# A change to a kernel

A Trainium2 kernel in raw Bass. Each change is traced through the code before it is run; then its result is given, and at the end why.

## The inputs

From the reference program:

~~~python
D_MODEL = 1024
BATCH = 1
SEQ = 256
DEPTH = 2
GRID_W = 64
CTX_LEN = 256
N_MIXERS = 2
MIXER_ATTN = 0
MIXER_POOL = 1
N_HEADS = 8
HEAD_DIM = 64
V_DIM = 2 * HEAD_DIM
QK_WIDTH = N_HEADS * 2 * HEAD_DIM
V_WIDTH = N_HEADS * V_DIM
ROPE_BASE = 10000.0
ROPE_PAIRS_PER_AXIS = HEAD_DIM // 4
POOL_WINDOWS = (2, 4, 8, 16)
N_POOL_GROUPS = len(POOL_WINDOWS)
POOL_GROUP = D_MODEL // N_POOL_GROUPS
D_FF = -(-8 * D_MODEL // (3 * 256)) * 256
Q_BLOCK = 128
ALPHA = (2.0 * DEPTH) ** 0.25
BETA = (8.0 * DEPTH) ** -0.25
LN_EPS = 1e-5
N_MOD = 6
N_ATTN_LAYERS = (DEPTH + 1) // 2
N_POOL_LAYERS = DEPTH // 2
DEPTH_2 = 1
NORM_EPS = 1e-6
REL_BUCKETS = 32
REL_MAX_DIST = 2048
A_HEADS = 8
A_IDX_HEADS = 4
A_IDX_DIM = 64
A_TOPK_MAX = 256
B_HEADS = 8
B_KV_HEADS = 2
B_GROUP = B_HEADS // B_KV_HEADS
B_CMP_LEN = 32
B_CMP_STRIDE = 16
B_SEL_LEN = 64
B_SEL_TOPK_MAX = 16
B_WINDOW = 512
B_Q_BLOCK = 64
C_GROUPS = ((128, 1), (512, 4), (2048, 16))
C_HEADS_PER_GROUP = 4
C_PAD = 2048
def setup_inputs(seed=0):
    out = dict(first_inputs(seed))
    for name, value in second_inputs(seed + 1).items():
        if name != "x":
            out[name + "_2"] = value
    return out
def setup_inputs(seed=0):
    import zlib
    import numpy as np
    out = dict(_drawn_inputs(seed))
    spreads = {}
    factors = {'b_mod': 4.26,
     'attn_lambda': 8.0,
     'attn_subln_g': 22.889,
     'pool_scale': 20.444,
     'qk_norm_g_2': 3.462}
    for name, (base, spread) in spreads.items():
        noise = np.random.default_rng([zlib.crc32(name.encode()), seed]).standard_normal(out[name].shape)
        drawn = base * np.exp(spread * noise) if base else spread * noise
        out[name] = jnp.asarray(drawn.astype(out[name].dtype))
    for name, factor in factors.items():
        out[name] = (out[name] * factor).astype(out[name].dtype)
    return out
~~~

## The kernel

This version passes the check below. Parts that the changes do not touch are left out, as marked.

~~~python
from contextlib import ExitStack
import numpy as np
import concourse.bass as bass
from concourse import mybir
F32 = mybir.dt.float32
F32R = mybir.dt.float32r
ALU = mybir.AluOpType
ACT = mybir.ActivationFunctionType
AX = mybir.AxisListType.X
P = 128
SEQ = 256
TT = SEQ // P
D = 1024
KC = D // P
NB = 512
PK = 4
HEADS = 8
HD = 64
# ... lines 19 to 22 left out
LAM_INIT = 0.8 - 0.6
# ... lines 24 to 32 left out
BQ, BKC, BVC, BKS, BVS, BKW, BVW, BG = 964, 1476, 1604, 1732, 1860, 1988, 2116, 2244
# ... lines 34 to 39 left out
N_CMP = (SEQ - CMP_LEN) // CMP_STRIDE + 1
C_GROUPS = ((128, 1), (512, 4), (2048, 16))
BUCKETS, MAX_DIST = 32, 2048
REL_HEADS = 28
SROW = 384
# ... lines 45 to 66 left out
def shape_constants():
# ... lines 68 to 81 left out
    table = np.concatenate([np.eye(P), rope_cos, causal, cmp_mask], axis=1).astype(np.float32)
# ... lines 83 to 105 left out
def w_panels(a):
    out = []
    def add(key, w, kg, chunks, lo, hi, at=None):
        at = kg * PK if at is None else at
        src = w[at * P:(at + chunks) * P, lo:hi].rearrange("(c p) n -> p c n", p=P)
# ... lines 111 to 118 left out
        for kg, (lo, hi) in enumerate(OUT_GROUPS):
# ... lines 120 to 124 left out
    for nb, kg in QKV_ORDER:
        add(("qkv", nb, kg), a["attn_w_qkv"][0], kg, PK, nb * NB, nb * NB + NB)
    for kg in range(2):
# ... lines 128 to 134 left out
        for kg in range(2):
# ... lines 136 to 140 left out
    for kind, nb, br, kg in DENSE:
        key = dense_key(kind, nb, br) + (kg,)
# ... lines 143 to 149 left out
    for kg in range(2):
# ... lines 151 to 154 left out
def build(nc, a, out, scratch):
    panels = w_panels(a)
    panel_at = {key: i for i, (key, *_) in enumerate(panels)}
    with ExitStack() as ctx:
        def sb(name, cols, parts=P):
            return ctx.enter_context(nc.sbuf_tensor(name, [parts, cols], F32))
        def sem(name):
            return ctx.enter_context(nc.semaphore(name))
        def v3(ap, a_):
            return ap.rearrange("p (a b) -> p a b", a=a_)
        def parts(name, cols_, stack=ctx):
            return [stack.enter_context(nc.sbuf_tensor(f"{name}_{x}", [P, cols_], F32R)) for x in ("hi", "lo")]
        with ExitStack() as shared:
            ring_lo = [shared.enter_context(nc.sbuf_tensor(f"ring_lo{i}", [P, PK * NB], F32R)) for i in range(RING)]
        ring = [sb(f"ring{i}", PK * NB) for i in range(RING)]
        w_hi_buf = [ctx.enter_context(nc.sbuf_tensor(f"w_hi{i}", [P, PK * NB], F32R)) for i in range(PARTS)]
        with ExitStack() as shared:
            ff_parts = parts("ff", FC * SEQ, shared)
            shared.enter_context(nc.sbuf_tensor("between", [P, 12288 - 2 * FC * SEQ], F32))
            hc_lo = shared.enter_context(nc.sbuf_tensor("hc_lo", [P, KC * 2 * SEQ], F32R))
        with ExitStack() as shared:
            shared.enter_context(nc.sbuf_tensor("under_features", [P, TT * ZW], F32))
# ... lines 177 to 182 left out
        x_tok = sb("x_tok", TT * D)[:].rearrange("p (t n) -> p t n", t=TT)
        y_tok = sb("y_tok", TT * D)[:].rearrange("p (t n) -> p t n", t=TT)
        table = sb("table", P + TT * 2 * HD + SEQ + TT * N_CMP)
        ident = table[:, 0:P]
        rope_cos = table[:, P:P + SEQ]
        causal = table[:, P + 4 * HD:P + 4 * HD + SEQ]
        cmp_mask = v3(table[:, P + 4 * HD + SEQ:], TT)
# ... lines 190 to 194 left out
        cs_in = v3(sb("cs_in", 16)[:], 2)
        cs = sb("cs", 46)
        modacc_raw = sb("modacc", MODS * NB)
        modacc = v3(modacc_raw[:], MODS)
        tmp = v3(sb("tmp", 2 * NB)[:], 2)
        small = sb("small", 368)
        ln_cols = v3(sb("ln_cols", 8 * KC)[:], 8)
# ... lines 202 to 205 left out
        srow = sb("srow", SROW, REL_HEADS)
        posT = sb("posT", 32)
        lam = sb("lam", 8)
# ... lines 209 to 225 left out
        prob = [aux[:, 9216 + NB * i:9216 + NB * i + NB] for i in range(6)] + \
               [big[:, 10240 + NB * i:10240 + NB * i + NB] for i in range(2)]
        aT = v3(y_tok[:, 1, :], 2)
        o_rows = [y_tok[:, 0, 0:NB], y_tok[:, 0, NB:2 * NB], big[:, 11264:11264 + NB], aT[:, 0, :]]
        z = v3(big[:, 0:TT * ZW], TT)
        ft = v3(big[:, TT * ZW:TT * ZW + 28 * SEQ], 28)
        bias = v3(aux[:, 0:REL_HEADS * SEQ], REL_HEADS)
        masked_bias = [v3(aux[:, 8 * SEQ:8 * SEQ + 8 * P], 8), v3(aux[:, 12 * SEQ:20 * SEQ], 8)]
        kdup = aux[:, 7168:9728].rearrange("p (t b n) -> p t b n", t=TT, b=10)
        y_flat = y_tok.rearrange("p t n -> p (t n)")
        lbuf = [aux[:, 9216:9216 + SLOT], aux[:, 9216 + SLOT:9216 + 2 * SLOT], y_flat[:, 0:SLOT]]
        lbuf_a = [lbuf[0][:, 0:NB], lbuf[1][:, 0:NB], lbuf[0][:, NB:2 * NB]]
        gated_part = [lbuf[0][:, 2 * NB:3 * NB], lbuf[1][:, NB:2 * NB]]
# ... lines 239 to 241 left out
        pT = [aux[:, 7680 + NB * i:7680 + NB * i + NB] for i in range(3)] + \
             [modacc_raw[:, NB:2 * NB], y_flat[:, SLOT:SLOT + NB]]
        z_sq = v3(aux[:, 11264:12288], TT)
        rel = v3(aux[:, 10240:10240 + 4 * SEQ], 4)
        v_spread = modacc_raw[:, 0:NB].rearrange("p (g h n) -> p g h n", g=2, h=4)
# ... lines 247 to 251 left out
        cmp_k = srow[0:N_CMP, :]
# ... lines 253 to 255 left out
        pcT = v3(table[:, P:P + 2 * P], 2)
        colsrc, possrc, oh_sb, rm_sb, rel_sb = (
            big[0:N_COLS, 0:P], big[0:32, 128:256], big[0:32, 256:640], big[0:REL_HEADS, 640:1024],
            big[0:32, 1024:1024 + REL_HEADS])
        lam_in = v3(big[:, 1100:1356], 4)
        lnsrc = big[0:8 * KC, 1356:1356 + P]
        banks_raw = ctx.enter_context(nc.psum_tensor("bank", [P, 8 * NB], F32))
        psum = [banks_raw[:, NB * i:NB * i + NB] for i in range(8)]
        filled = [sem(f"bank_filled{i}") for i in range(8)]
        emptied = [sem(f"bank_emptied{i}") for i in range(8)]
        w_landed = [sem(f"w_landed{i}") for i in range(RING)]
        w_used = sem("w_used")
        w_hi, w_lo, w_lo_mix, h_hi = sem("w_hi_by_act"), sem("w_lo_by_dve"), sem("mix_lo_by_pool"), sem("h_hi_done")
        odd_whole = sem("odd_chunks_whole")
        w_hi_first = sem("w_hi_first_by_dve")
# ... lines 271 to 276 stand in the diff
        lam_sum, lam_exp, gates_done = sem("lam_sum"), sem("lam_exp"), sem("gates_done")
        pair_hi = sem("pair_out_hi")
        rows_landed, poolm_landed, psc_landed = sem("rows_landed"), sem("pool_m_landed"), sem("pscale_landed")
        srow_done, srow_stored, bias_landed = sem("srow_done"), sem("srow_stored"), sem("bias_landed")
        consts_done, csil_done = sem("consts_done"), sem("csil_done")
        dve_step = sem("dve_step")
        rope_done, x_done, g1_used, g2_used, ln_used = (
            sem("rope_done"), sem("x_done"), sem("g1_used"), sem("g2_used"), sem("ln_rows_used"))
        var_done, rstd_done = sem("var_done"), sem("rstd_done")
        nmax_done, probs_done, o_done = sem("nmax_done"), sem("probs_done"), sem("o_done")
        sq_done, x_gained, mix_done = sem("sq_done"), sem("x_gained"), sem("mix_done")
        x_second = sem("x_second_tile")
        ssq_done, y_centred, xn_first = sem("x_squares_done"), sem("y_centred_by_act"), sem("xn_first_tile")
        mean_done = sem("first_tile_mean")
        xn_done, dup_done, k_normed = sem("xn_done"), sem("dup_done"), sem("k_normed")
        z_sq_used = sem("z_squares_used")
        xc_done, ckd_done = sem("xc_done"), sem("ckd_done")
        rel_used, l_done, exp2_done, p_done = (
            sem("rel_used"), sem("logits_done"), sem("exp2_done"), sem("p_done"))
        cmp_l_done, cmp_exp_done, cmp_p_done, spread_done, v_spread_done = (
            sem("cmp_logits_done"), sem("cmp_exp_done"), sem("cmp_p_done"), sem("spread_done"), sem("v_spread_done"))
        out_stored = sem("out_stored")
        n1 = 48 * DEPTH
        small_loads = [
# ... lines 301 to 308 left out
            (rm_sb, a["const_rowmask"]),
# ... lines 310 to 314 left out
        block = ctx.enter_context(nc.Block())
        uses, where = [0] * 8, {}
        POOLS = {"gemm": (0, 1, 2, 3, 4, 5), "misc": (6, 7), "z": (0, 1, 2, 3), "side": (4, 5, 6, 7), "unit": (0, 1, 4, 5, 6), "mix": (2, 3), "O2": (7,),
                 "unitA": (1, 4, 0), "mixA": (5, 6, 2, 3), "cmp": (6, 7, 7), "mixed": (0, 1, 4, 7),
                 "dense": (0, 1, 2, 3), "pre": (4, 5, 6, 7), "score": (4, 5, 6, 7), "out": (4, 5)}
# ... lines 320 to 324 left out
        def result(eng, key):
            b, n = where[key]
            eng.wait_ge(filled[b], n)
            return psum[b]
        def empties(ins, key):
            ins.then_inc(emptied[where[key][0]], 1)
        def wait_emptied(eng, key):
            b, n = where[key]
            eng.wait_ge(emptied[b], n)
# ... lines 334 to 341 left out
        def raw_panel(i):
            _, _, chunks, width = panels[i]
            return ring[i % RING][:, 0:chunks * width].rearrange("p (c n) -> p c n", c=chunks)
        def panel_part(i, x):
            _, _, chunks, width = panels[i]
            buf = ring_lo[i % RING] if x else w_hi_buf[ordinal[i] % PARTS]
            return buf[:, 0:chunks * width].rearrange("p (c n) -> p c n", c=chunks)
        def wait_landed(eng, i):
            eng.wait_ge(w_landed[i % RING], 16 * landings(i))
        def wait_hi_free(eng, i):
            if ordinal[i] >= PARTS:
                eng.wait_ge(*done[split_panels[ordinal[i] - PARTS]])
        def high_parts(i):
# ... lines 355 to 361 stand in the diff
            eng.wait_ge(w_hi, high_parts(i) - 1)
        def wait_lo(eng, i):
            if lo_by_pool[i]:
                eng.wait_ge(w_lo_mix, by_pool[i])
            else:
                eng.wait_ge(w_lo, by_dve[i])
        def splitter(one):
            nxt = [0]
            def split_to(i):
                while nxt[0] <= min(i, len(panels) - 1):
                    if nxt[0] in ordinal:
                        one(nxt[0])
                    nxt[0] += 1
# ... lines 375 to 387 left out
        def mod_first_panel(eng, n):
            if n >= MODS:
                result(eng, ("modrow", n - MODS))
            e = FIRST[n]
            eng.dma_start(modring[n % MODS], a["w_mod"][0, :, e * NB:(e + 1) * NB]
                          .rearrange("(p j) n -> p j n", j=KC)).then_inc(mod_landed[n % MODS], 16)
        def mod_half_panel(eng, m):
            if m < MODS:
                result(eng, ("modrow", N_FIRST - MODS + m))
            else:
                eng.wait_ge(mod_acc, m - MODS + 1)
            l, comp = divmod(COMPS[m // 2], 6)
            j0 = (m % 2) * (KC // 2)
            rows = a["w_mod"][l, :, comp * D:(comp + 1) * D].rearrange("(p j) n -> p j n", j=KC)
            eng.dma_start(modhalf[m % MODS], rows[:, j0:j0 + KC // 2, :]).then_inc(mod_landed[m % MODS], 16)
        def mod_is_row(comp):
            return comp in (2, 5, 8, 11)
# ... lines 405 to 411 stand in the diff
        def probs_turned(u):
            return aT[:, u % 2, :] if u < 10 else prob[(u - 2) % 8]
        NMIN, SUM0, SUM1, MIXED, HEAD = 176, 128, 144, 160, 184
# ... lines 415 to 419 left out
        pieces = [panel + (tt,) for panel in DENSE for tt in range(TT)]
# ... lines 421 to 423 left out
        def dense_panel(piece):
            kind, nb, br, kg, tt = piece
            return panel_at[dense_key(kind, nb, br) + (kg,)]
# ... lines 427 to 483 left out
        def _(pe):
            released = [0]
            next_panel = [0]
# ... lines 487 to 496 left out
            def panel(key, low=True):
                i = panel_at[key]
                assert i == next_panel[0], key
                next_panel[0] += 1
                if i not in ordinal:
                    wait_landed(pe, i)
                    return [raw_panel(i)]
                wait_hi(pe, i)
                if low:
                    wait_lo(pe, i)
                return [panel_part(i, 0), panel_part(i, 1)]
# ... lines 508 to 514 left out
            def sweeps(stage, key, chunks, inputs):
                for wx, hx in ((0, 0), (1, 0), (0, 1)):
                    if wx:
                        wait_lo(pe, panel_at[key])
# ... lines 519 to 553 left out
            def gemm_by_tile(stage, lhs, groups, inputs, sums={}, pool="gemm", early=None):
                last = groups[-1][1] - 1
                for kg, (lo, hi) in enumerate(groups):
                    final = hi - 1 == last
                    both = (stage, 1, kg) not in panel_at
                    for nb in range(2):
                        by_sweeps = stage == "w_out" and nb == 0
                        if nb == 0 or not both:
                            w = panel((stage, nb, kg), not by_sweeps)
                        cut = slice(nb * NB, nb * NB + NB) if both else slice(0, NB)
# ... lines 564 to 586 left out
                        if early is not None and (kg, nb) == (0, 0):
# ... lines 588 to 590 left out
            def keep_busy(pool, n):
# ... lines 592 to 594 left out
                for _ in range(n):
                    mm(psum[b][:, 0:P], ident, ident, True, True)
            def transposes(key, sources, pool="gemm"):
                bank = take(key, pool)
                for i, src in enumerate(sources):
                    ins = nc.tensor.transpose(bank[0:src.shape[1], i * P:i * P + src.shape[0]], src,
                                              ident[0:src.shape[0], 0:src.shape[0]])
                fills(ins, key)
            def mod_rows_first(n, pool):
                pe.wait_ge(mod_landed[n % MODS], 16 * (n // MODS + 1))
                bank = take(("modrow", n), pool)
                for j in range(KC):
                    q = 32 * (j % 4)
                    ins = mm(bank[q:q + 32, :], cs[:, 2 * j:2 * j + 32], modring[n % MODS][:, j, :], j < 4, j >= 4)
                fills(ins, ("modrow", n))
# ... lines 610 to 615 left out
            def mod_sums(comp):
                pe.wait_ge(mod_acc, 2 * turn_of[comp] + 2)
                if mod_is_row(comp):
                    for half in range(2):
                        bank = take(("mod", comp, half), "misc")
                        fills(mm(bank[:, :], ones[:, :], modacc[:, half, :], True, True), ("mod", comp, half))
                else:
                    bank = take(("mod", comp, 0), "misc")
# ... lines 624 to 626 left out
            def x_transposes_by_tile(stage, version, pools, idle):
                keep_busy(*idle)
                for tt in range(TT):
                    for ch in range(KC):
# ... lines 631 to 636 left out
                        ins = nc.tensor.transpose(part[:, tt * P:(tt + 1) * P], y_tok[:, tt, ch * P:(ch + 1) * P], ident)
# ... lines 638 to 641 left out
            def ffn(name):
                for nb in range(FNB):
                    banks = [take((name, "g", nb)), take((name, "u", nb))]
                    for kg in range(2):
                        w = panel((name + "_in", nb, kg), nb > 0)
# ... lines 647 to 669 left out
                                    fills(ins, (name, "gu"[half], nb))
                        release((name + "_in", nb, kg), ins, (name, "u", nb) if kg == 1 else None)
                    if (name, nb) in COMP_AT:
# ... lines 673 to 695 stand in the diff
            def keys(hg, kg, j):
                key, h = ("qkv", 2 + hg, kg), 4 * hg + j
                if j == 0:
                    held["k"] = panel(key)
# ... lines 700 to 703 left out
                    ins = product(bank, [x[:, c, j * P:(j + 1) * P] for x in held["k"]],
                                  [x[:, kg * PK + c, :] for x in hcT], kg == 0 and c == 0, kg == 1 and c == PK - 1)
                if kg == 1:
# ... lines 707 to 713 stand in the diff
                    if kg == 0:
                        take(("Q", 2 * hg + pr), "out" if hg == 0 else "dense")
                    bank = psum[where[("Q", 2 * hg + pr)][0]]
                    for s in range(2):
                        j = 2 * pr + s
                        for c in range(PK):
# ... lines 720 to 725 stand in the diff
                        between()
                release(key, ins, ("Q", 2 * hg + 1) if kg == 1 else None)
            def vals(hg, kg, tt):
                key = ("qkv", 4 + hg, kg)
                if tt == 0:
                    held["v"] = panel(key)
# ... lines 732 to 741 left out
            def swap_keys(pr):
# ... lines 743 to 745 left out
                fills(mm(v3(take(("swapK", pr), "misc"), 2), swap, kT[:, 2 * pr:2 * pr + 2, SEQ:], True, True), ("swapK", pr))
            def swap_queries(pr):
                wait_emptied(pe, ("Q", pr))
                fills(mm(v3(take(("swapQ", pr), "misc"), 2), swap, qT[:, 2 * pr:2 * pr + 2, :], True, True), ("swapQ", pr))
            def scores(u):
# ... lines 751 to 753 left out
                for m in range(2):
                    rows = slice(m * HD, (m + 1) * HD)
                    fills(mm(take(("S", u, m), "score"), qT[rows, h, qt * P:(qt + 1) * P], kT[rows, h, :],
                             True, True), ("S", u, m))
            def turn_probs(u):
                pe.wait_ge(probs_done, u + 1)
                transposes(("PT", u), [prob[u % 8][:, kb * P:(kb + 1) * P] for kb in range(4)], "misc")
# ... lines 761 to 773 left out
                    fills(ins, ("O", u // 4))
            def late_columns():
                for n in (2, 3):
# ... lines 777 to 795 stand in the diff
                                     (x, y, c) == (0, 0, 0), False)
                release(key, ins)
            def late_keys():
                key = ("qkv", 2, 1)
                w = panel(key)
# ... lines 801 to 805 left out
                        if c == PK - 1:
                            fills(ins, ("K", h))
                release(key, ins, ("K", 3))
# ... lines 809 to 817 stand in the diff
                swap_keys(1)
            def second_keys_and_queries():
                for i in range(8):
# ... lines 821 to 831 left out
                queries(1, 0)
# ... lines 833 to 836 left out
                queries(1, 1)
# ... lines 838 to 862 left out
            def wo_by_sweeps(kg, tts):
                key = ("wo", 0, kg)
                w = held["o", 0] = panel(key, False)
                for wx, hx in ((0, 0), (1, 0), (0, 1)):
                    if wx:
                        wait_lo(pe, panel_at[key])
# ... lines 869 to 882 left out
            def wo(nb, kg, tt):
                if tt == 0:
                    held["o", nb] = panel(("wo", nb, kg))
# ... lines 886 to 912 left out
            o_transposes(1, "misc")
# ... lines 914 to 917 left out
            x_transposes_by_tile("ffn0_h", 0, ("out", "misc"), ("misc", 10))
            ffn("ffn0")
            keep_busy("misc", 4)
            pe.wait_ge(poolm_landed, 16)
            for kt in range(TT):
                for ch in range(KC):
                    if ch % PK == 0:
                        pe.wait_ge(xn_done if kt else xn_first, 3 + ch // PK)
                    if kt == 0:
                        take(("pl", ch), "gemm" if ch < len(POOLS["gemm"]) else "misc")
# ... lines 928 to 1139 left out
            def mixed_transposes(half):
                pe.wait_ge(mix_done, half + 1)
                for ch in range(PK * half, PK * half + PK, 2):
                    transposes(turned("mixed", ch), [y_tok[:, tt, c * P:(c + 1) * P] for c in (ch, ch + 1)
# ... lines 1144 to 1152 left out
            assert next_panel[0] == len(panels)
        @block.scalar
        def _(act):
            def split_hi(i):
# ... lines 1157 to 1160 left out
                if lo_by_pool[i]:
                    half = panels[i][2] // 2
                    for lo, hi in ((0, half), (half, 2 * half)):
                        nc.scalar.activation(panel_part(i, 0)[:, lo:hi, :], raw_panel(i)[:, lo:hi, :], ACT.Copy)\
                            .then_inc(w_hi, 1)
                else:
                    nc.scalar.activation(panel_part(i, 0), raw_panel(i), ACT.Copy).then_inc(w_hi, 1)
            split_to = splitter(split_hi)
            def highs(stage, dst, func, kw=lambda ch: {}, chunks=range(KC)):
                for lo in range(chunks[0], chunks[-1] + 1, PK):
                    for ch in range(lo, lo + PK):
                        part = turned_part(result(act, turned(stage, ch)), ch)
                        nc.scalar.activation(dst[:, ch, :], part, func, **kw(ch)).then_inc(h_hi, 1)
# ... lines 1174 to 1179 left out
            def row_load(dst, src, sem_):
                act.dma_start(dst, src.partition_broadcast(P)).then_inc(sem_, 16)
            def bias_row(dst, l, comp, sem_):
                row_load(dst, a["b_mod"][l, comp * D:(comp + 1) * D], sem_)
            def ln_load(n):
                act.wait_ge(ln_used, n)
                for i, w in enumerate(("ln_g", "ln_b")):
# ... lines 1187 to 1199 stand in the diff
            def normalise_first(n):
                centred[0] += 1
                act.wait_ge(mean_done, centred[0])
                y = y_tok[:, 0, :]
# ... lines 1204 to 1206 left out
                for half in range(2):
                    y = y_tok[:, 0, half * NB:half * NB + NB]
                    nc.scalar.activation(y, y, ACT.Copy, scale=small[:, 32:33]).then_inc(xn_first, 1)
            CONTEXT, LATENT = slice(0, SEQ), slice(SEQ, 2 * SEQ)
            def high_tokens(ch):
                bank = result(act, ("pre", ch))
# ... lines 1213 to 1223 left out
            for ch in (4, 6):
                empties(nc.scalar.activation(whole[:, ch, :], result(act, ("pre", ch))[:, :], ACT.Copy), ("pre", ch))
# ... lines 1226 to 1228 left out
            for ch in range(PK, KC):
                wait_emptied(act, ("pre", ch))
# ... lines 1231 to 1239 left out
            def value_copy(hg, tt):
                empties(nc.scalar.activation(v_tok[:, tt, hg * NB:hg * NB + NB], result(act, ("V", hg, tt))[:, :],
                                             ACT.Copy), ("V", hg, tt))
            def exps(u):
# ... lines 1244 to 1251 left out
                for m, dst in enumerate((prob[u % 8], tmp[:, u % 2, :])):
                    o = NMIN + 2 * (u % 4) + m
                    s = (SUM0, SUM1)[m] + u
                    empties(nc.scalar.activation(dst, result(act, ("S", u, m))[:, :], ACT.Exp,
# ... lines 1256 to 1267 left out
            def scores_out(hg):
                first = panel_at[("qkv", 4 + hg, 0)]
# ... lines 1270 to 1292 left out
            act.wait_ge(srow_done, 1)
            act.dma_start(scratch, srow[:, :].unsqueeze(1).broadcast_to([REL_HEADS, P, SROW])).then_inc(srow_stored, 16)
# ... lines 1295 to 1371 left out
            def features(*firsts):
                for b0 in firsts:
                    n = 1 if b0 in (4, 7) else 2
                    src = v3(result(act, ("ft", b0))[:, 0:n * SEQ], n)
# ... lines 1376 to 1413 left out
            def dense_out(piece):
# ... lines 1415 to 1417 left out
                if kind == "mix" and kg == 1:
                    at = MIX_Z[nb, br]
                    empties(nc.scalar.activation(z[:, tt, at:at + NB], result(act, ("mix", (nb, br), tt))[:, :], ACT.Tanh,
# ... lines 1421 to 1435 left out
            def pair_out(u):
                key, at = out_group(u)
                if at == 3:
                    src = result(act, key)[:, :]
                    dst = out_high(u // 4)
                    src = src.rearrange("p (t n q) -> p t n q", t=TT, n=2) if UNITS2[u][0] == "C" else v3(src, 4)
                    nc.scalar.activation(dst, src, ACT.Copy, scale=0.5).then_inc(pair_hi, 1)
            for nb in range(Z_BESIDE):
# ... lines 1444 to 1448 left out
                if nb == 4:
# ... lines 1450 to 1452 left out
                    nc.scalar.activation(cs_in[:, 0, 0:1], ident[:, 0:1], ACT.Exp)
# ... lines 1454 to 1495 left out
            for nb in range(2):
                for tt in range(TT):
                    wait_emptied(act, ("w_out", nb, tt))
                    half = slice(nb * NB, nb * NB + NB)
                    nc.scalar.activation(y_tok[:, tt, half], x_tok[:, tt, half], ACT.Square,
# ... lines 1501 to 1505 left out
        def _(dve):
            steps = [0]
            V = nc.vector
            def step(ins):
                ins.then_inc(dve_step, 1)
                steps[0] += 1
            def settle():
                dve.wait_ge(dve_step, steps[0])
            def split_lo(i):
# ... lines 1515 to 1521 stand in the diff
            split_to = splitter(split_lo)
            highs, wholes = [0], [0]
            def lows(stage, dst, shift=None, scale=None, chunks=range(KC)):
                assert highs[0] == HIGHS_BEFORE[stage] + chunks[0]
                for ch in chunks:
# ... lines 1527 to 1531 left out
                    if shift is not None and ch % 2 == 0:
# ... lines 1533 to 1536 left out
                    hi = dst[0][:, ch, :].bitcast(F32)
                    if shift is not None:
                        ins = V.tensor_tensor(dst[1][:, ch, :], full, hi, ALU.subtract)
                    elif scale is not None:
                        ins = V.scalar_tensor_tensor(dst[1][:, ch, :], part, scale(ch), hi, ALU.mult, ALU.subtract)
                    else:
                        ins = V.tensor_tensor(dst[1][:, ch, :], part, hi, ALU.subtract)
# ... lines 1544 to 1549 left out
            step(V.memset(cs[:, 16:46], 0.0))
# ... lines 1551 to 1560 left out
            settle()
            V.memset(small[:, 47:48], 0.0).then_inc(consts_done, 1)
            bank = result(dve, "cols")
            empties(V.tensor_copy(cols[:, :], bank[:, 0:N_COLS]), "cols")
# ... lines 1565 to 1585 stand in the diff
                empties(V.tensor_copy(modacc[:, n % MODS, :], result(dve, ("modrow", n))[:, :]), ("modrow", n))
            def mod_first(n):
                comp, half = divmod(FIRST[n], 2)
                src = result(dve, ("modcol", n))[:, 0:8].rearrange("p (s c) -> p c s", c=2)
                bcol = cols[:, COL_BMOD + comp * KC + half * 4:COL_BMOD + comp * KC + half * 4 + 4]
                step(V.scalar_tensor_tensor(modcol[:, comp, half * 4:half * 4 + 4], src[:, 0, :], float(comp),
                                            bcol, ALU.add, ALU.add))
# ... lines 1593 to 1598 stand in the diff
                highs[0] += 1
                dve.wait_ge(h_hi, highs[0])
                if ch % 2:
                    for lo, slot in ((0, 2), (SEQ, 0)):
# ... lines 1603 to 1605 left out
                empties(V.tensor_tensor(hcT[1][:, ch, :], full, hcT[0][:, ch, :].bitcast(F32), ALU.subtract), ("pre", ch))
            def mod_product(m, js=range(KC // 2)):
# ... lines 1608 to 1616 left out
                for j in js:
                    jj = (m % 2) * (KC // 2) + j
                    c = cs[:, 2 * jj:2 * jj + 1]
# ... lines 1620 to 1630 left out
            def mod_finish(comp):
                if mod_is_row(comp):
                    for half in range(2):
                        cols_ = slice(half * NB, half * NB + NB)
                        bank = result(dve, ("mod", comp, half))
                        dst = (g1row if comp % 6 == 2 else g2row)[:, cols_]
                        dve.wait_ge(g_landed[comp % 6], 16 * (comp // 6 + 1))
                        empties(V.tensor_tensor(dst, bank[:, :], dst, ALU.add), ("mod", comp, half))
                else:
                    bank = result(dve, ("mod", comp, 0))
                    b0 = COL_BMOD + comp * KC
                    slot = {3: 4, 4: 5, 6: 0, 7: 1, 9: 6, 10: 7}[comp]
                    empties(V.scalar_tensor_tensor(modcol[:, slot, :], bank[:, 0:KC], 1.0 if comp in (4, 7, 10) else 0.0,
# ... lines 1644 to 1664 stand in the diff
                dve.wait_ge(h_hi, highs[0])
                for lo, slot in ((0, 2), (SEQ, 0)):
                    step(V.tensor_scalar(full[:, lo:lo + SEQ], full[:, lo:lo + SEQ], mod_col(slot + 1)(ch),
                                         mod_col(slot)(ch), ALU.mult, ALU.add))
                settle()
                V.tensor_tensor(hcT[1][:, ch, :], full, hcT[0][:, ch, :].bitcast(F32), ALU.subtract)\
                    .then_inc(late_tokens, 1)
            def turn_pair(kind, pr):
                buf = (kT[:, 2 * pr:2 * pr + 2, SEQ:] if kind == "K" else qT[:, 2 * pr:2 * pr + 2, :])
                t = v3(tmp[:, 0, :], 2)
                if pr == 0 and kind == "K":
                    dve.wait_ge(turn_landed, 16)
                sin2 = rope_sin.unsqueeze(1).broadcast_to([P, 2, SEQ])
                cos2 = rope_cos.unsqueeze(1).broadcast_to([P, 2, SEQ])
                settle()
                empties(V.tensor_tensor(t, v3(result(dve, ("swap" + kind, pr))[:, :], 2), sin2, ALU.mult), ("swap" + kind, pr))
                step(V.tensor_tensor(buf, buf, cos2, ALU.mult))
                wait_emptied(dve, ("swap" + kind, pr))
# ... lines 1683 to 1687 left out
            def maxima(u):
# ... lines 1689 to 1692 left out
                V.tensor_reduce(small[:, o:o + 2], v3(banks_raw[:, NB * b:NB * b + 2 * NB], 2), AX, ALU.min)\
                    .then_inc(nmax_done, 1)
            def combine(u):
# ... lines 1696 to 1700 left out
                step(V.scalar_tensor_tensor(f, f, lam[:, 5:6], s0, ALU.mult, ALU.mult))
# ... lines 1702 to 1708 left out
            def head_var(g):
# ... lines 1710 to 1713 left out
                step(V.tensor_reduce(ssq, v3(tmp[:, g % 2, :], 4), AX, ALU.add))
# ... lines 1715 to 1724 left out
            def o_lows(hg):
                for pr in (2 * hg, 2 * hg + 1):
# ... lines 1727 to 1729 left out
                    part = slice(2 * pr, 2 * pr + 2)
                    empties(V.scalar_tensor_tensor(hT[1][:, part, :], v3(bank[:, :], 2), cols[:, COL_SUB:COL_SUB + 1],
                                                   hT[0][:, part, :].bitcast(F32), ALU.mult, ALU.subtract), ("oT", pr))
            def maxima_and_mixes(hg, m):
                first = panel_at[("qkv", 4 + hg, 0)]
# ... lines 1735 to 1784 left out
            def residual_piece(stage, gate, nb, tt):
                sl = slice(nb * NB, nb * NB + NB)
                y = y_tok[:, tt, sl]
                if (stage, nb, tt) == ("poolw", 0, 0):
                    dve.wait_ge(x_gained, 1)
                empties(V.tensor_tensor(y, result(dve, (stage, nb, tt))[:, :], gate[:, sl], ALU.mult), (stage, nb, tt))
# ... lines 1791 to 1824 left out
            def normalise_second():
                for half in range(2):
                    y = y_tok[:, 1, half * NB:half * NB + NB]
                    V.tensor_scalar(y, y, mean(1), rstd(1), ALU.subtract, ALU.mult).then_inc(xn_done, 1)
# ... lines 1829 to 1969 left out
            def doubled(*which):
                for i in which:
                    bank = result(dve, ("dupT", i))
                    for half in range(2):
                        rows = slice(half * HD, (half + 1) * HD)
                        for lo in range(2):
                            win = bank[rows, lo * CMP_STRIDE:lo * CMP_STRIDE + N_CMP * CMP_STRIDE]
                            win = win.rearrange("p (n l j) -> p j l n", l=8, j=2)[:, half, :, :]
                            pos = posT[rows, (i // 2) * 16 + lo * 8:(i // 2) * 16 + lo * 8 + 8]
# ... lines 1979 to 2024 left out
            def compressed_keys():
                bank = result(dve, "kcT")
                src = bank[:, 0:2 * P].rearrange("p (g n) -> p g n", g=2)[:, :, 0:N_CMP]
# ... lines 2028 to 2035 left out
            def compressed_scores():
                for half in range(2):
                    src = result(dve, ("cmpS", half))[:, 0:P].rearrange("p (t h n) -> p t h n", t=TT, h=4)
# ... lines 2039 to 2041 left out
            def compressed_logits():
# ... lines 2043 to 2051 left out
                V.tensor_tensor(cmp_heads, cmp_heads, over_cmp(c_max), ALU.subtract).then_inc(cmp_l_done, 1)
# ... lines 2053 to 2069 left out
            def top_keys(i):
                qt, it = divmod(i, TOPK // 8)
                src = score[qt] if it == 0 else work[qt]
# ... lines 2073 to 2085 left out
            for tt in range(TT):
                src = z[:, tt, BKC:BKC + 4 * HD].rearrange("p (b n) -> p b n", b=4)
# ... lines 2088 to 2133 left out
            def logits(u):
# ... lines 2135 to 2172 left out
                V.tensor_reduce(small[:, o:o + n], v3(L[:, 0:2 * segs * nk], n), AX, ALU.min).then_inc(l_done, 1)
# ... lines 2174 to 2194 left out
            def pair_low(u):
                key, at = out_group(u)
                if at == 3:
# ... lines 2198 to 2200 left out
                    if UNITS2[u][0] == "C":
                        src = bank[:, :].rearrange("p (t n q) -> p t n q", t=TT, n=2)
# ... lines 2203 to 2283 left out
            def residual(stage, nb, tt):
                x = x_tok[:, tt, nb * NB:nb * NB + NB]
# ... lines 2286 to 2307 left out
        def _(pool):
            roots = [0]
            def mix_lo(i):
                if lo_by_pool[i]:
                    for c in range(panels[i][2]):
# ... lines 2313 to 2316 left out
                        ins = nc.gpsimd.tensor_tensor(panel_part(i, 1)[:, c, :], raw_panel(i)[:, c, :],
                                                      panel_part(i, 0)[:, c, :].bitcast(F32), ALU.subtract)
                    ins.then_inc(w_lo_mix, 1)
            split_to = splitter(mix_lo)
            def inverse_root(src, dst, exponent):
                roots[0] += 1
                pool.wait_ge(var_done, roots[0])
                nc.gpsimd.tensor_tensor(dst, src, exponent, ALU.pow).then_inc(rstd_done, 1)
# ... lines 2325 to 2336 left out
            def token_roots(dst=small[:, 32:34]):
                inverse_root(small[:, 24:26], dst, neghalf[:, 0:2])
            def first_tile_affine():
                x = x_tok[:, 0, :]
                pool.wait_ge(x_second, 1)
                nc.gpsimd.tensor_tensor(x, y_tok[:, 0, :], ln_rows[:, 0, :], ALU.mult).then_inc(x_gained, 1)
                pool.wait_ge(x_gained, 1)
                nc.gpsimd.tensor_tensor(x, x, ln_rows[:, 1, :], ALU.add).then_inc(ln_used, 1)
            pool.wait_ge(consts_done, 1)
# ... lines 2346 to 2360 left out
        @block.sync
        def _(sp):
            def row_load(dst, src, sem_):
# ... lines 2364 to 2378 stand in the diff
                slot = raw_panel(i)
                for src, lo, n in srcs:
                    sp.dma_start(slot[:, :, lo:lo + n], src).then_inc(w_landed[i % RING], 16)
                if i == RING:
                    row_load(g1row, a["b_mod"][0, 2 * D:3 * D], g_landed[2])
                if key == ("ffn1_in", 6, 0):
                    sp.wait_ge(srow_stored, 16)
                    sp.wait_ge(mod_acc, N_HALVES)
                    sp.dma_start(bias, bass.AP(scratch.tensor, P - 1, [[SROW - 1, P], [P * SROW, REL_HEADS], [1, SEQ]]))\
                        .then_inc(bias_landed, 16)
            for nb in range(2):
                for tt in range(TT):
                    wait_emptied(sp, ("ffn2_out", nb, tt))
                    half = slice(nb * NB, nb * NB + NB)
                    sp.dma_start(out[0, tt * P:(tt + 1) * P, half], x_tok[:, tt, half]).then_inc(out_stored, 16)
            sp.wait_ge(out_stored, 32 * TT)
_INS = ["x", "c", "ctx", "c_ctx", "w_mod", "b_mod", "ln_g", "ln_b", "attn_w_qkv", "attn_lambda",
# ... lines 2396 to 2398 left out
def kernel(**inputs):
# ... lines 2400 to 2406 left out
    out = nc.dram_tensor("out", (1, SEQ, D), F32, kind="ExternalOutput").ap()
    scratch = nc.dram_tensor("bias_rows", (REL_HEADS, P, SROW), F32, kind="Internal").ap()
    build(nc, args, out, scratch)
    return _run(nc, [arrays], core_ids=[0]).results[0]["out"]
~~~

## The check

Each version is built for the chip and then run in the instruction-level simulator with its race detector on. The run must end, and the outputs must be finite and agree with the reference within bounds. A version can fail by a data race, a semaphore race, a deadlock, NaN or inf, wrong values, a read of memory that it has not written, or a refusal by the build. The simulator fills memory that was never written with NaN and refuses most reads of bytes that still belong to an earlier tile. The race detector takes semaphore waits and drains, with what follows from them, as order. Queue order serves between TensorE's matmuls and transposes, except in the row-tile case below; on another engine it does not order a compute instruction's write after an earlier compute instruction's read, whatever the distance. It also counts as data races, when nothing orders them, two engines on one PSUM bank and 32-partition quadrant, reads included; two matmuls from different row tiles of one tiling mode into one bank and quadrant; and two Pool instructions in which different Q7 cores both read or both write the same 16 partitions, the cores being counted from each operand's start partition. A wait on an engine's compute instruction covers its earlier compute instructions. Most reads of SBUF or PSUM bytes last written under another tensor's name are refused, padding included.

## Change 1, to the kernel above

~~~diff
--- before.py
+++ after.py
@@ -271,6 +271,8 @@
         mod_landed = [sem(f"mod_landed{i}") for i in range(MODS)]
         mod_acc = sem("mod_acc")
         x_landed, ctx_landed, c_landed = sem("x_landed"), sem("ctx_landed"), sem("c_landed")
+        x_late, ctx_late, ident_landed, rows_in = (
+            sem("x_late_channels_landed"), sem("ctx_late_channels_landed"), sem("ident_landed"), sem("small_rows_landed"))
         table_landed, cols_landed, lam_landed = sem("table_landed"), sem("cols_landed"), sem("lam_landed")
         turn_landed, late_tokens = sem("rope_turn_landed"), sem("late_tokens_low")
         ln_landed, g_landed = sem("ln_landed"), {2: sem("g1_bias_landed"), 5: sem("g2_bias_landed")}
@@ -355,7 +357,7 @@
             return ordinal[i] + by_pool[i]
         def wait_hi(eng, i):
             if i == 0:
-                eng.wait_ge(w_hi_first, 1)
+                eng.wait_ge(w_hi_first, PK)
             else:
                 eng.wait_ge(w_hi, high_parts(i))
         def wait_hi_half(eng, i):
@@ -405,7 +407,7 @@
         HALF_AT = {("ffn0", nb): m for nb, m in ((0, 8), (1, 9), (3, 10), (4, 11), (6, 12), (7, 13), (9, 14))}
         HALF_AT.update({("ffn1", 1): 18, ("ffn1", 2): 19})
         COMP_AT = {("ffn0", 0): 9, ("ffn0", 3): 5, ("ffn0", 6): 6, ("ffn0", 9): 7, ("ffn1", 4): 11}
-        N_SMALL_LOADS = len(small_loads)
+        N_COL_LOADS, N_SMALL_LOADS = 6, len(small_loads)
         ROOTS_BEFORE_TILES, ROOTS_BEFORE_Z = 4, 13
         neg_mean = small[:, 28:29]
         UNITS0 = [(hg, qt, j) for hg in range(2) for qt in range(TT) for j in range(4)]
@@ -673,23 +675,24 @@
                         mod_sums(COMP_AT[(name, nb)])
                 gemm_by_tile(name + "_out", lambda tt, c: token_tile(ffT, c, tt), OUT_GROUPS,
                              lambda c: ((name, "u", c // 2),), {2: 8, 5: 10} if name == "ffn0" else {})
-            pe.wait_ge(table_landed, 16)
-            pe.wait_ge(cols_landed, 16 * N_SMALL_LOADS)
+            pe.wait_ge(ident_landed, 16)
+            pe.wait_ge(cols_landed, 16 * N_COL_LOADS)
             transposes("cols", [colsrc], "pre")
+            pe.wait_ge(csil_done, 1)
+            pe.wait_ge(consts_done, 1)
+            mod_rows_first(0, "pre")
+            pe.wait_ge(rows_in, 16 * (N_SMALL_LOADS - N_COL_LOADS))
             transposes("ln_cols", [lnsrc], "pre")
             transposes("pos", [possrc], "pre")
             fills(mm(take("srow", "pre")[0:REL_HEADS, 0:SROW], rel_sb, oh_sb, True, True), "srow")
-            pe.wait_ge(csil_done, 1)
-            pe.wait_ge(consts_done, 1)
-            for n in (0, 1):
-                mod_rows_first(n, "pre")
-            pe.wait_ge(x_landed, 16)
-            pe.wait_ge(ctx_landed, 16)
+            mod_rows_first(1, "pre")
             def tokens(ch, pool):
                 transposes(("pre", ch), [t_[:, tt, ch * P:(ch + 1) * P] for t_ in (y_tok, x_tok) for tt in range(TT)],
                            pool)
             for n in (0, 1):
                 mod_columns_first(n, "pre")
+            pe.wait_ge(x_landed, 16)
+            pe.wait_ge(ctx_landed, 16)
             for ch in range(PK):
                 tokens(ch, "pre")
             held = {}
@@ -707,7 +710,7 @@
                     fills(ins, ("K", h))
                 if j == 3:
                     release(key, ins, ("K", h) if kg == 1 else None)
-            def queries(hg, kg, between=None):
+            def queries(hg, kg, between=None, later=None):
                 key = ("qkv", hg, kg)
                 w = panel(key)
                 for pr in range(2):
@@ -720,6 +723,8 @@
                             ins = product(bank[:, s * SEQ:(s + 1) * SEQ], [x[:, c, j * P:(j + 1) * P] for x in w],
                                           [x[:, kg * PK + c, SEQ:] for x in hcT], kg == 0 and c == 0 and s == 0,
                                           kg == 1 and c == PK - 1, skip_group_check=True)
+                        if (pr, s) == (1, 0) and later is not None:
+                            later()
                     if kg == 1:
                         fills(ins, ("Q", 2 * hg + pr))
                     if pr == 0 and between is not None:
@@ -777,19 +782,24 @@
                     mod_columns_first(n, "misc")
             def early_keys():
                 key = ("qkv", 2, 0)
-                w = panel(key, False)
+                assert panel_at[key] == next_panel[0] == 0
+                next_panel[0] += 1
+                w = [panel_part(0, 0), panel_part(0, 1)]
                 for h in range(4):
                     take(("K", h), "dense")
                 for x, y in ((0, 0), (1, 0), (0, 1)):
                     if x:
                         wait_lo(pe, panel_at[key])
                     if y:
+                        pe.wait_ge(x_late, 16)
+                        pe.wait_ge(ctx_late, 16)
                         for ch in range(PK, KC):
                             tokens(ch, "pre")
                     for c in range(PK):
                         if y:
                             wait_emptied(pe, ("pre", c))
                         elif not x:
+                            pe.wait_ge(w_hi_first, c + 1)
                             pe.wait_ge(h_hi, c + 1)
                         for h in range(4):
                             ins = mm(psum[where[("K", h)][0]], w[x][:, c, h * P:(h + 1) * P], hcT[y][:, c, :],
@@ -809,9 +819,8 @@
             def first_keys_and_queries():
                 keep_busy("dense", 4)
                 early_keys()
-                for n in (2, 3):
-                    mod_rows_first(n, "misc")
-                queries(0, 0, late_columns)
+                mod_rows_first(2, "misc")
+                queries(0, 0, lambda: mod_rows_first(3, "misc"), late_columns)
                 late_keys()
                 queries(0, 1)
                 swap_keys(0)
@@ -1187,13 +1196,16 @@
                     row_load(ln_rows[:, i, :], a[w][n // 2, n % 2, :], ln_landed)
             act.dma_start(cs_in[:, 0, :], a["c"].rearrange("a (p j) -> p (a j)", p=P)).then_inc(c_landed, 16)
             act.dma_start(cs_in[:, 1, :], a["c_ctx"].rearrange("(p j) -> p j", p=P)).then_inc(c_landed, 16)
-            act.dma_start(table[:, :], a["const_table"]).then_inc(table_landed, 16)
-            for dst, src in small_loads:
+            act.dma_start(ident, a["const_table"][:, 0:P]).then_inc(ident_landed, 16)
+            for dst, src in small_loads[:N_COL_LOADS]:
                 act.dma_start(dst, src).then_inc(cols_landed, 16)
+            act.wait_ge(c_landed, 32)
+            nc.scalar.activation(cs[:, 0:16].rearrange("p (j c) -> p c j", c=2), cs_in, ACT.Silu).then_inc(csil_done, 1)
+            for dst, src in small_loads[N_COL_LOADS:]:
+                act.dma_start(dst, src).then_inc(rows_in, 16)
             act.dma_start(lam_in, a["attn_lambda"][0].partition_broadcast(P)).then_inc(lam_landed, 16)
             act.dma_start(big[:, 11776:12160], a["const_turn"]).then_inc(turn_landed, 16)
-            act.wait_ge(c_landed, 32)
-            nc.scalar.activation(cs[:, 0:16].rearrange("p (j c) -> p c j", c=2), cs_in, ACT.Silu).then_inc(csil_done, 1)
+            act.dma_start(table[:, P:], a["const_table"][:, P:]).then_inc(table_landed, 16)
             act.wait_ge(lam_sum, 1)
             nc.scalar.activation(lam[:, 2:4], lam[:, 0:2], ACT.Exp).then_inc(lam_exp, 1)
             centred = [0]
@@ -1515,7 +1527,8 @@
                 if not lo_by_pool[i]:
                     if i == 0:
                         wait_landed(dve, 0)
-                        V.tensor_copy(panel_part(0, 0), raw_panel(0)).then_inc(w_hi_first, 1)
+                        for c in range(PK):
+                            V.tensor_copy(panel_part(0, 0)[:, c, :], raw_panel(0)[:, c, :]).then_inc(w_hi_first, 1)
                     wait_hi(dve, i)
                     V.tensor_tensor(panel_part(i, 1), raw_panel(i), panel_part(i, 0).bitcast(F32), ALU.subtract)\
                         .then_inc(w_lo, 1)
@@ -1565,21 +1578,6 @@
             wait_emptied(dve, "cols")
             step(V.tensor_scalar(cols[:, COL_SUB:COL_SUB + 1], cols[:, COL_SUB:COL_SUB + 1], 1.0 - LAM_INIT, None,
                                  ALU.mult))
-            empties(V.tensor_copy(ln_cols, v3(result(dve, "ln_cols")[:, 0:8 * KC], 8)), "ln_cols")
-            empties(V.tensor_copy(posT[:, :], result(dve, "pos")[:, 0:32]), "pos")
-            bank = result(dve, "srow")
-            empties(V.tensor_tensor(srow[:, :], bank[0:REL_HEADS, 0:SROW], rm_sb, ALU.add), "srow")
-            wait_emptied(dve, "srow")
-            V.memset(lam[:, 7:8], 0.0).then_inc(srow_done, 1)
-            dve.wait_ge(lam_landed, 16)
-            lp = small[:, 128:256]
-            step(V.tensor_tensor(v3(lp, 2), lam_in[:, 0:4:2, :], lam_in[:, 1:4:2, :], ALU.mult))
-            settle()
-            V.tensor_reduce(lam[:, 0:2], v3(lp, 2), AX, ALU.add).then_inc(lam_sum, 1)
-            dve.wait_ge(lam_exp, 1)
-            step(V.tensor_tensor(lam[:, 4:5], lam[:, 3:4], lam[:, 2:3], ALU.subtract))
-            settle()
-            step(V.tensor_scalar(lam[:, 5:6], lam[:, 4:5], -LAM_INIT, None, ALU.add))
             def mod_copy(n):
                 if n >= MODS:
                     result(dve, ("modcol", n - MODS))
@@ -1593,6 +1591,25 @@
                 empties(V.scalar_tensor_tensor(modcol[:, 2 + comp, half * 4:half * 4 + 4], src[:, 1, :],
                                                float(comp), bcol, ALU.add, ALU.add), ("modcol", n))
                 wait_emptied(dve, ("modcol", n))
+            mod_copy(0)
+            empties(V.tensor_copy(ln_cols, v3(result(dve, "ln_cols")[:, 0:8 * KC], 8)), "ln_cols")
+            empties(V.tensor_copy(posT[:, :], result(dve, "pos")[:, 0:32]), "pos")
+            bank = result(dve, "srow")
+            empties(V.tensor_tensor(srow[:, :], bank[0:REL_HEADS, 0:SROW], rm_sb, ALU.add), "srow")
+            wait_emptied(dve, "srow")
+            V.memset(lam[:, 7:8], 0.0).then_inc(srow_done, 1)
+            mod_copy(1)
+            mod_first(0)
+            mod_first(1)
+            dve.wait_ge(lam_landed, 16)
+            lp = small[:, 128:256]
+            step(V.tensor_tensor(v3(lp, 2), lam_in[:, 0:4:2, :], lam_in[:, 1:4:2, :], ALU.mult))
+            settle()
+            V.tensor_reduce(lam[:, 0:2], v3(lp, 2), AX, ALU.add).then_inc(lam_sum, 1)
+            dve.wait_ge(lam_exp, 1)
+            step(V.tensor_tensor(lam[:, 4:5], lam[:, 3:4], lam[:, 2:3], ALU.subtract))
+            settle()
+            step(V.tensor_scalar(lam[:, 5:6], lam[:, 4:5], -LAM_INIT, None, ALU.add))
             def low_tokens(ch):
                 bank = result(dve, ("pre", ch))
                 full = whole[:, ch, :]
@@ -1644,21 +1661,17 @@
                                                    cols[:, b0:b0 + KC], ALU.add, ALU.add), ("mod", comp, 0))
             def wait_mod(comp):
                 wait_emptied(dve, ("mod", comp, 1 if mod_is_row(comp) else 0))
-            mod_copy(0)
-            mod_copy(1)
-            mod_first(0)
-            mod_first(1)
             split_to(0)
             for ch in range(PK):
                 low_tokens(ch)
             split_to(1)
             for ch in (5, 7):
                 empties(V.tensor_copy(whole[:, ch, :], result(dve, ("pre", ch))[:, :]), ("pre", ch))
-            split_to(2)
             mod_copy(2)
             mod_copy(3)
             mod_first(2)
             mod_first(3)
+            split_to(2)
             for ch in range(PK, KC):
                 full = whole[:, ch, :]
                 highs[0] += 1
@@ -2364,15 +2377,19 @@
                 sp.dma_start(dst, src.partition_broadcast(P)).then_inc(sem_, 16)
             mod_first_panel(sp, 0)
             mod_first_panel(sp, 1)
-            sp.dma_start(x_tok, a["x"][0].rearrange("(t p) d -> p t d", p=P)).then_inc(x_landed, 16)
-            sp.dma_start(y_tok, a["ctx"][0].rearrange("(t p) d -> p t d", p=P)).then_inc(ctx_landed, 16)
+            def channels(sl, x_sem, ctx_sem):
+                for dst, src, sem_ in ((x_tok, a["x"], x_sem), (y_tok, a["ctx"], ctx_sem)):
+                    sp.dma_start(dst[:, :, sl], src[0].rearrange("(t p) d -> p t d", p=P)[:, :, sl]).then_inc(sem_, 16)
+            channels(slice(0, NB), x_landed, ctx_landed)
             halves_before = {RING: [0], 5: [1], 6: [2], 8: [3], 10: [4, 5], 11: [6], 12: [7], 15: [8], 17: [9], 24: [10],
                              26: [11], 30: [12], 32: [13], 36: [14], 38: [15], 41: [16], 43: [17], 48: [18], 50: [19]}
             for i, (key, srcs, chunks, width) in enumerate(panels):
                 for m in halves_before.get(i, []):
                     mod_half_panel(sp, m)
+                if i == 1:
+                    channels(slice(NB, D), x_late, ctx_late)
+                    mod_first_panel(sp, 2)
                 if i == 2:
-                    mod_first_panel(sp, 2)
                     mod_first_panel(sp, 3)
                 if i >= RING:
                     sp.wait_ge(*done[i - RING])
~~~

### Trace

1. The hunks in order:
   - New semaphores `x_late`, `ctx_late`, `ident_landed`, `rows_in`.
   - `wait_hi` for panel 0 asks `w_hi_first` for PK = 4.
   - `N_COL_LOADS` = 6.
   - PE opening: `ident_landed` replaces `table_landed`; modrow 0 moves up in pool "pre" (banks 4-7); the x/ctx waits move down.
   - `queries` gains `later`.
   - `early_keys` waits per chunk, and on `x_late` and `ctx_late`.
   - Modrow 3 moves into `queries`.
   - ACT: the table load becomes two DMAs, `ident` first and `table[:, P:]` last; the small loads split; the Silu moves up.
   - DVE: panel 0's copy becomes four; the `ln_cols`/`pos`/`srow`/`lam` work moves behind `mod_copy(0)`; `split_to(2)` moves after `mod_first(3)`.
   - SP: x and ctx load in channel halves; `mod_first_panel(sp, 2)` moves to i == 1.

2. `w_hi_first`: four `tensor_copy` instructions with `.then_inc(w_hi_first, 1)` give 1, 2, 3, 4. PE waits `c + 1` before chunk c, so the first trip waits 1 and the last waits 4. DVE's own `wait_hi(dve, 0)` asks for 4 before the subtraction reads the high parts. All increments come from one queue in order, so no wait can be met by the wrong one. Each copy is SBUF to SBUF of `[128, 512]`, legal on VectorE. This holds.

3. Does `early_keys` lose a wait by bypassing `panel`? The old `panel(key, False)` called `wait_hi`; the chunk waits at x = y = 0 reach 4 by c = 3, and the later sweeps follow them. `next_panel[0] += 1` is kept, and `wait_lo` still precedes the x = 1 sweep. Nothing is lost there.

4. Banks of "pre" in take order: cols, modrow 0, ln_cols, pos, srow, modrow 1, modcol 0, modcol 1. Taking the first as bank 4: 4, 5, 6, 7, 4, 5, 6, 7. DVE empties in the order cols, modrow 0, ln_cols, pos, srow, modrow 1, modcol 0, modcol 1. Each reuse waits on a release earlier in DVE's list, so there is no cycle. Modcol 0 needs `mod_copy(0)`, which precedes it. `mod_copy(1)` needs modrow 1, for which PE needs `rows_in`, the second panel landing and bank 5, released by `mod_copy(0)`.

5. Can ACT block this? It waits `c_landed` 32 for two loads already issued, then the Silu, then the remaining loads. It reaches `act.wait_ge(lam_sum, 1)` after issuing everything. DVE gives `lam_sum` after `mod_first(1)`, which depends on PE work that needs no later ACT instruction. PE's modrow 0 waits `csil_done` and `consts_done`, both produced early. No deadlock here.

6. The small loads: PE waits `16 * N_COL_LOADS` = 96 for cols, and `16 * (N_SMALL_LOADS - 6)` on a separate semaphore for the rest. Both are full counts of their semaphores. Whether exactly the first six entries fill `colsrc` rests on left-out lines. `rm_sb`, read by DVE in the srow addition, is reached through PE's `rows_in` wait and the srow fill if it is in the second part; the printed entry stands after eight left-out lines.

7. x and ctx: channels 0 to 511 land under `x_landed`/`ctx_landed`, and PE waits both before `tokens(0..3)`, which read columns 0 to 511. `tokens(4..7)` read 512 to 1023 after `x_late` and `ctx_late` at 16. SP issues the late half before panel 1 and before any wait. `mod_first_panel(sp, 2)` waits at most for a modrow that PE fills early (if MODS is 2, modrow 0). That closes.

8. `queries(0, 0, lambda: mod_rows_first(3, "misc"), late_columns)`: row 3 runs after pr = 0, and `late_columns` after (pr, s) = (1, 0). The Q bank is in "out" (4, 5) and the inserted work in "misc" (6, 7), so the open Q group's bits are not cleared. DVE runs `split_to(1)` before `mod_copy(2)`, so panel 1's low part does not wait on the modrows. The moved `split_to(2)` now follows `mod_first(3)`, and panel 2 is needed by PE only in `late_keys`, after `late_columns`. Nothing waits in a ring.

9. The table. Before, one DMA wrote all of `table`, and PE's first instruction was `pe.wait_ge(table_landed, 16)`. Everything that followed PE through `filled` semaphores inherited it. Now PE waits `ident_landed`, raised by a DMA that writes only columns 0 to 127. Columns from 128 up arrive by `act.dma_start(table[:, P:], ...).then_inc(table_landed, 16)`. Who waits `table_landed`? The diff removes the one printed wait and adds none.

10. Who reads those columns? `rope_cos = table[:, P:P + SEQ]`, columns 128 to 383. `turn_pair("K", 0)` on DVE does `dve.wait_ge(turn_landed, 16)`, settles, takes the "swapK" result, then `step(V.tensor_tensor(buf, buf, cos2, ALU.mult))`, where `cos2` is `rope_cos`. Could `turn_landed` cover the table? It belongs to the DMA into `big[:, 11776:12160]`, issued before the table's remainder; and the Trainium skill's DMA page says that completion is not FIFO per issuing engine, so its full count does not show that the table's remainder landed. `settle` covers only DVE steps.

11. Could the "swapK" chain carry it? PE's printed waits before `swap_keys` are `ident_landed`, `cols_landed`, `rows_in`, `csil_done`, `consts_done`, the x/ctx pairs, panels and banks. ACT's later Exp waits `lam_sum`, not its own DMA. Printed ACT and SP code has no wait on `table_landed` either. Three lines of `swap_keys` and some elsewhere are left out; being unchanged, they would need a wait on `table_landed` that was redundant behind PE's opening one.

12. `causal` and `cmp_mask` lie in the same DMA, and `pcT` later reuses columns 128 to 383. An access there may stand on the same missing edge. In time the table probably lands long before, so stale or NaN values are unlikely, but the detector takes waits, not elapsed time.

13. Weighing: banks, panel 0 counts, modrow order and token halves close. On the printed lines the DMA write of `table[:, P:]` and DVE's read of `rope_cos` have no order on any schedule. The forecast is a data race, first met at `turn_pair("K", 0)`; the remaining doubt is an unseen wait on `table_landed`.

Verdict before the run: it fails with a data race (chance of passing: 14 in 100).

### Result

The version failed with a data race.

~~~text
RaceCondition: Single-core race (core 0)
READ(table) without proper synchronization with prior op WRITE(table) that updates table_landed to 16, but this READ only waited on table_landed >= 0. The prior op is SDMA packets on HWDGE queue of Activation (qActDynamicHW) engines 0,1,2,3,4,5,6,7,8,9,10,11,12,13,14,15 (#23 on engine 0).
Prior Instruction I-7854 : ACT DMACopy out=[dt.float32@table_set+128:[[670, 128], [1, 542]]] in=[dt.float32@const_table_set+128:[[670, 128], [1, 542]]] queue=qActDynamicHW mode=Copy oob_is_err=True cce_op=AluOpType.bypass single_packet=False ant_dge_precooked=True  update:S[table_landed]+=16
Current Instruction I-9236 : DVE TensorTensor out=[dt.float32@big_set+2304:[[16384, 128], [512, 2], [1, 256]]] in=[dt.float32@big_set+2304:[[16384, 128], [512, 2], [1, 256]], dt.float32@table_set+128:[[670, 128], [0, 2], [1, 256]]] op=AluOpType.mult  update:S[dve_step]++1
~~~

## Trying a fix

Step 10 found this: the message's WRITE I-7854 is the ACT load of `table[:, P:]`, its READ I-9236 the DVE multiplication by `cos2`, which counted only `table_landed >= 0`. A wait for 16 beside `turn_landed` orders this reader and, likely, the later ones of step 12.

~~~diff
--- before.py
+++ after.py
@@ -1688,4 +1688,5 @@
                 if pr == 0 and kind == "K":
                     dve.wait_ge(turn_landed, 16)
+                    dve.wait_ge(table_landed, 16)
                 sin2 = rope_sin.unsqueeze(1).broadcast_to([P, 2, SEQ])
                 cos2 = rope_cos.unsqueeze(1).broadcast_to([P, 2, SEQ])
~~~

DVE now counts the full 16 before its first printed read of `rope_cos`, and PE and ACT work that follows DVE inherits the order. ACT issues the load before its wait on `lam_sum`, with no wait that needs this DVE step, so no ring arises. The remaining risk is a left-out reader of `causal` or `cmp_mask` that follows PE but not this step, or a later fault hidden so far; both look small. Chance of passing: 90 in 100.

The patched version passed the check.

The run confirms that the added wait closes the race and that the check finds no second fault behind it; the patched version was not run on a chip. The patch cures the fault and takes back nothing of the change: DVE waits only at its first printed read of `rope_cos`, and PE's opening stays on `ident_landed`. That the same wait orders the readers of `causal` and `cmp_mask` rested on left-out lines, and the check found no race there.

## Why change 1 failed

The rule, from the check's text, is that a read of what a DMA wrote must be ordered after it by semaphore waits or drains, with what follows from them, such as a wait that covers the DMA's increment, in the reader's own queue or on a path of waits that leads to the reader. Before the change PE's `pe.wait_ge(table_landed, 16)` protected this read, because DVE inherited it through the filled banks.

On a chip the same order is missing: by the Trainium skill's DMA page only the full 16 means that all the data landed, so `rope_cos` could be read stale. How often that would happen is not run; the load's long lead may hide it.

The trace in hindsight. Steps 9 and 10 hold and decided it. Step 11's list of PE's printed waits is incomplete: `early_keys` also has `pe.wait_ge(h_hi, c + 1)`, which ACT raises, and `mod_rows_first` has a wait on `mod_landed`; by the message, neither brings a wait on `table_landed`. Recounted: columns 128 to 383, banks 4 to 7 taken twice, 96 for the six column loads and `w_hi_first` up to 4 agree with the code.

Step 11 rested on left-out lines of `swap_keys`; the message's `table_landed >= 0` settles that no wait on it stood on the way to this read. Step 4 rested on the unprinted `take`, step 6 on the unprinted order of `small_loads`, step 8 on the unprinted panel order; the patched version passed with those lines unchanged. Step 12's remark that the table "probably lands long before" is a guess.

To carry over. When one DMA is split and an engine's wait moves to the first part's semaphore, list every reader of the remaining columns, including engines that inherited the old wait through another engine, and find for each a wait on the second DMA's full count, its own or one that it inherits.
